# A change to a kernel

A Trainium2 kernel in raw Bass. Each change is traced through the code before it is run; then its result is given, and at the end why.

## The inputs

From the reference program:

~~~python
D_MODEL = 2048
BATCH = 1
SEQ = 256
DEPTH = 2
EPS = 1e-6
POOL_WINDOWS = (2, 4, 8, 16)
POOL_GROUPS = len(POOL_WINDOWS)
POOL_WIDTH = D_MODEL // 2
POOL_GC = POOL_WIDTH // POOL_GROUPS
DSA_HEADS = 16
DSA_HEAD_DIM = 64
DSA_WIDTH = DSA_HEADS * DSA_HEAD_DIM
IDX_HEADS = 16
IDX_DIM = 64
DSA_MAX_TOPK = 256
Q_BLOCK = 128
SWA_Q_HEADS = 32
SWA_KV_HEADS = 4
SWA_HEAD_DIM = 64
SWA_WIDTH = SWA_Q_HEADS * SWA_HEAD_DIM
WINDOW = 128
NUM_BUCKETS = 32
MAX_DISTANCE = 1024
BIAS_HEADS = 32
EVEN_SPLITS = (POOL_WIDTH, POOL_WIDTH,
               DSA_WIDTH, DSA_HEAD_DIM, DSA_HEAD_DIM,
               DSA_WIDTH,
               IDX_HEADS * IDX_DIM, IDX_DIM, IDX_HEADS)
EVEN_IN = sum(EVEN_SPLITS)
EVEN_OUT_IN = POOL_WIDTH + DSA_WIDTH
ODD_SPLITS = (SWA_WIDTH, SWA_KV_HEADS * SWA_HEAD_DIM, SWA_KV_HEADS * SWA_HEAD_DIM, SWA_WIDTH)
ODD_IN = sum(ODD_SPLITS)
DEPTH_2 = 1
N_HEADS = 8
HEAD_DIM = 128
ATTN_W = N_HEADS * HEAD_DIM
MOBA_BLOCK = 256
MOBA_TOPK = 3
LRU_CONV = 4
def setup_inputs(seed=0):
    out = dict(first_inputs(seed))
    for name, value in second_inputs(seed + 1).items():
        if name != "x":
            out[name + "_2"] = value
    return out
def setup_inputs(seed=0):
    import zlib
    import numpy as np
    out = dict(_drawn_inputs(seed))
    spreads = {}
    factors = {'even_norm': 2.721,
     'even_pool_scale': 5.976,
     'even_q_gain': 8.0,
     'even_k_gain': 8.0,
     'odd_norm': 8.0,
     'odd_q_gain': 8.0,
     'odd_k_gain': 8.0,
     'odd_sinks': 8.775,
     'norm_mix_g_2': 12.13,
     'gate_b_2': 30.915,
     'rel_table_2': 200.0,
     'lru_ba_2': 200.0,
     'lru_bx_2': 200.0,
     'norm_mlp_g_2': 110.139,
     'final_g_2': 21.78,
     'lru_conv_b_2': 64.0,
     'lru_lambda_2': 26.472,
     'w_attn_o_2': 7.786,
     'lru_conv_w_2': 8.0,
     'lru_wa_2': 8.0,
     'lru_wx_2': 8.0,
     'w_lru_o_2': 8.0}
    for name, (base, spread) in spreads.items():
        noise = np.random.default_rng([zlib.crc32(name.encode()), seed]).standard_normal(out[name].shape)
        drawn = base * np.exp(spread * noise) if base else spread * noise
        out[name] = jnp.asarray(drawn.astype(out[name].dtype))
    for name, factor in factors.items():
        out[name] = (out[name] * factor).astype(out[name].dtype)
    return out
~~~

## The kernel

This version passes the check below. Parts that the changes do not touch are left out, as marked.

~~~python
import math
from contextlib import ExitStack, contextmanager
import numpy as np
import concourse.bass as bass
from concourse import mybir
F32 = mybir.dt.float32
F32R = mybir.dt.float32r
ALU = mybir.AluOpType
ACT = mybir.ActivationFunctionType
AX_X = mybir.AxisListType.X
P = 128
T = 256
D = 2048
NT = D // P
# ... lines 15 to 18 left out
SUB = 1024
AHEAD = 4
RING = 8
# ... lines 22 to 35 left out
MIX_BLOCKS = L3_BLOCKS + 24
OUT_BLOCKS = MIX_BLOCKS + 8
# ... lines 38 to 46 left out
L2_KEYS, L2_HEADS = 8, (9, 10, 12, 13)
L3_CONV, L3_GATES, L3_LRU, L3_SC = 28, 48, 59, 48
L1_OUT_TILES = (8, 9, 10, 11, 0, 1, 2, 3, 4, 5, 6, 7, 12, 13, 14, 15)
WIDE = 512
# ... lines 51 to 56 stand in the diff
                  ("pool_scale", HALF), ("dsa_q", 1), ("dsa_k", 1), ("swa_q", 1), ("swa_k", 1),
                  ("conv_w", 4 * HALF), ("conv_b", HALF), ("ba", HALF),
                  ("bx", HALF), ("lam", HALF), ("sc_w", 3 * HALF), ("sinks", SWA_HEADS)):
    SMALL[_name] = N_SMALL
    N_SMALL += _n
class Count:
    def __init__(self, sem):
        self.sem, self.base, self.i, self.step = sem, 0, None, 0
    @property
    def value(self):
        return self.base if self.i is None else self.i * self.step + self.base
    def add(self, n=1):
        self.base += n
        return self.value
@contextmanager
def loop(eng, n, steps):
    starts = [c.base for c, _ in steps]
    with eng.Fori(0, n) as i:
        for c, step in steps:
            c.i, c.step = i, step
        yield i
    for (c, step), start in zip(steps, starts):
        assert c.base == start + step, (c.sem, c.base - start, step)
        c.base, c.i = start + n * step, None
class Attention:
    def __init__(self, heads, hd, row0, at):
        self.heads, self.hd, self.row0, self.at = heads, hd, row0, at
# ... lines 84 to 104 left out
    def place(self, u, kt):
        chunk, qt, _ = self.units[u]
# ... lines 107 to 113 left out
    def high_at(self, u):
        last = u == len(self.units) - 1
# ... lines 116 to 124 left out
BEFORE = {}
# ... lines 126 to 131 left out
def build(nc, x_in, w_in, small_in_dram, tables_in, onehot_in, const_in, final_in, gate_in, out):
    n_subs = w_in.shape[0]
    bias_rows = nc.dram_tensor("bias_rows", [DSA_HEADS + SWA_HEADS + MOBA_HEADS, ROWS], F32, kind="Internal")
    place = [-(-nc.sbuf_base // 64) * 64]
    def fixed(name, shape, dt=F32):
        t = nc.alloc_sbuf_tensor_at(name, shape, dt, offset=place[0])
        place[0] += -(-4 * int(np.prod(shape[1:])) // 32) * 32
        assert place[0] <= nc.sbuf_usable_end, (name, place[0])
        return t
    def view(name, shape, offset, dt=F32):
        return nc.alloc_sbuf_tensor_at(name, shape, dt, offset=offset)
# ... lines 143 to 148 stand in the diff
        WL = view("WL", [P, RING, SUB], ring_at, F32R)
        WH = fixed("WH", [P, AHEAD, SUB], F32R)
        h_at = place[0]
        H2 = fixed("H2", [P, NT, 2, T], F32R)
        HH, HL = H2[:, :, 0, :], H2[:, :, 1, :]
        g_at = place[0]
        G2 = fixed("G2", [P, NT, 2, T], F32R)
        GH, GL = G2[:, :, 0, :], G2[:, :, 1, :]
        s_at = place[0]
        S = fixed("S", [P, 8 * HALF, T])
# ... lines 159 to 166 left out
        pts = fixed("pts", [P, 4, 512])
# ... lines 168 to 218 left out
        MIX = view("MIX", [P, 2, D], s_at)
        SG = view("SG", [P, 2, WIDE], s_at + 4 * 16 * T)
        YT = view("YT", [P, 2, WIDE], s_at + 4 * 20 * T)
        GATE_B = [view(f"GATE_B{k}", [P, D], s_at + 4 * t * T) for k, t in enumerate((24, 56, 32))]
# ... lines 223 to 233 stand in the diff
                enumerate(((DSA, unit(6)), (SWA, unit(6)), (MOBA, unit(7))))}
        GP = ctx.enter_context(nc.psum_tensor("GP", [P, 2, 4, T], F32))
        LOG = ctx.enter_context(nc.psum_tensor("LOG", [P, 2, 512], F32))
        PT = ctx.enter_context(nc.psum_tensor("PT", [P, 4, P], F32))
        OP = ctx.enter_context(nc.psum_tensor("OP", [P, 512], F32))
        def gate_sums(gate, n):
# ... lines 240 to 245 stand in the diff
        hi_ready, lo_ready, subs_used = sem("hi_ready"), sem("lo_ready"), sem("subs_used")
        highs_used = sem("highs_used")
        psum_free, lo_taken = sem("psum_free"), sem("lo_taken")
        consts_in = sem("consts_in")
        first_left = sem("first_left")
        gain_in, small_in, sq0_ready = sem("gain_in"), sem("small_in"), sem("sq0_ready")
        x_in_sem = [sem(f"x_in{k}") for k in range(4)]
        hh_ready, hl_ready = sem("hh_ready"), sem("hl_ready")
        gh_ready, gl_ready = sem("gh_ready"), sem("gl_ready")
        sq_ready, ssq_done = sem("sq_ready"), sem("ssq_done")
        var_ready, std_ready = sem("var_ready"), sem("std_ready")
        gate_ready = sem("gate_ready")
        dve_step, pool_step, act_step = sem("dve_step"), sem("pool_step"), sem("act_step")
        consts_set = sem("consts_set")
        rows_done, rows_copied, rows_stored = sem("rows_done"), sem("rows_copied"), sem("rows_stored")
        bias_in = [sem("bias_in0"), sem("bias_in1")]
        idx_ready, idx_free, relu_used = sem("idx_ready"), sem("idx_free"), sem("relu_used")
        score_ready, score_causal = sem("score_ready"), sem("score_causal")
        log_ready, log_free = sem("log_ready"), sem("log_free")
        max_ready, p_ready = sem("max_ready"), sem("p_ready")
        pt_ready, pt_taken, pv_done = sem("pt_ready"), sem("pt_taken"), sem("pv_done")
# ... lines 267 to 273 stand in the diff
        silu1, silu2, kv_head_ready = sem("silu1"), sem("silu2"), sem("kv_head_ready")
        once = {n: sem(n) for n in (
            "va_transposed", "va_taken", "ksq1", "ksq1_summed", "q1_squared", "q1_summed",
# ... lines 277 to 283 left out
        def _(sp):
            for k in range(AHEAD):
                sp.dma_start(X[:, 4 * k:4 * k + 4, :], x_in[:, 4 * k:4 * k + 4, :]).then_inc(x_in_sem[k], 16)
                sp.dma_start(RAW[:, k, :], w_in[k]).then_inc(raw_full[k], 16)
            for k in range(AHEAD, RING):
                sp.dma_start(RAW[:, k, :], w_in[k]).then_inc(raw_full[k], 16)
            with sp.Fori(1, n_subs // RING) as i:
                for k in range(RING):
                    sp.wait_ge(subs_used, RING * i + (k + 1 - RING))
                    sp.dma_start(RAW[:, k, :], w_in[RING * i + k]).then_inc(raw_full[k], 16)
            for h in range(2):
                sp.wait_ge(out_ready, 2 * h + 1)
                sp.dma_start(out[:, h, 0:2 * WIDE], Y[:, h, 0:2 * WIDE]).then_inc(out_done, 16)
                sp.wait_ge(third_ready, h + 1)
                sp.wait_ge(out_ready, 2 * h + 2)
                sp.dma_start(out[:, h, 2 * WIDE:], Y[:, h, 2 * WIDE:]).then_inc(out_done, 16)
            sp.wait_ge(out_done, 16 * 4)
        @block.tensor
        def _(pe):
            sub, blk = Count(subs_used), Count(psum_free)
# ... lines 304 to 313 left out
            def take_sub():
                pe.wait_ge(lo_ready, sub.value + 1)
                return sub.base % AHEAD, sub.base % RING
# ... lines 317 to 323 left out
            def gemm(R2, nkt=NT, k0=0, ready=None, tiles=None, tick=None, after={}, order=range(NT)):
                ps = halves_of(open_block())
                for group in [(j,) for j in range(nkt // 4)] if ready or tiles is not None else [range(nkt // 4)]:
                    for i, j in enumerate(group):
# ... lines 328 to 330 left out
                        pe.wait_ge(hi_ready, sub.value + i + 1)
                        wh = WH[:, (sub.base + i) % AHEAD].rearrange("p (k n) -> p k n", k=4)
                        for k in range(4):
                            if tiles is not None:
                                pe.wait_ge(hl_ready, tiles + 4 * j + k + 1)
# ... lines 336 to 338 left out
                        mm.then_inc(highs_used, 1)
                        if tick and j % 2:
                            tick(j // 2)
                    for j in group:
                        wl = WL[:, take_sub()[1]].rearrange("p (k n) -> p k n", k=4)
                        for k in range(4):
                            for n in range(2):
                                mm = pe.matmul(ps[:, n, 1, :], wl[:, k, n * P:(n + 1) * P],
                                               R2[:, k0 + order[4 * j + k], 0, :], start=False,
                                               stop=(4 * j + k == nkt - 1), skip_group_check=True)
                        mm.then_inc(subs_used, 1)
                        sub.add()
                        if j in after:
# ... lines 352 to 400 stand in the diff
                    if group[0] == 0:
                        places.append(halves_of(open_block()))
                    ps = places[b]
                    for i, j in enumerate(group):
                        if b == 0:
                            pe.wait_ge(gl_ready, waits[j])
                        pe.wait_ge(hi_ready, sub.value + i + 1)
                        wh = WH[:, (sub.base + i) % AHEAD].rearrange("p (k n) -> p k n", k=4)
# ... lines 409 to 412 left out
                        mm.then_inc(highs_used, 1)
                        tick(n)
                        n += 1
                    for j in group:
                        wl = WL[:, take_sub()[1]].rearrange("p (k n) -> p k n", k=4)
# ... lines 418 to 422 left out
                        mm.then_inc(subs_used, 1)
                        sub.add()
            def gemm_pair(R2, tiles, waits, tick):
                halves, n = [], 0
                for b, pairs in ((0, range(6)), (1, range(6)), (0, (6, 7)), (1, (6, 7))):
                    if pairs[0] == 0:
                        halves.append(GP[:, open_block() % 2])
                    for j in pairs:
                        if b == 0 and j % 2 == 0:
                            pe.wait_ge(gl_ready, waits[j // 2])
                        slot, low = take_sub()
                        wh = WH[:, slot].rearrange("p (k n) -> p k n", k=2)
                        wl = WL[:, low].rearrange("p (k n) -> p k n", k=2)
# ... lines 436 to 463 left out
            def attend(a, tick, q_of, k_of, v_of):
                u0, bank0, pk0, f0, _ = BEFORE[a]
                L = LBUF[a]
                for u, d, flush in reversed(a.due(tick)):
                    chunk, qt, _ = a.units[u]
# ... lines 469 to 524 left out
            def index(n):
                if n == 0:
                    pe.wait_ge(psum_free, 5)
                if n >= 2:
                    pe.wait_ge(idx_free, n)
                qt, even = [(qt, heads) for qt in (1, 0) for heads in index_banks(qt)][n]
                nk = P * (qt + 1)
                for m, h0 in enumerate(even):
                    for b in range(2):
                        h, r = h0 + b, slice(HD * b, HD * b + HD)
                        mm = pe.matmul(LOG[:, b, m * nk:(m + 1) * nk],
                                       S[r, h // 2, qt * P:(qt + 1) * P], IKT[r, 0:nk],
                                       start=True, stop=True, skip_group_check=True)
                        if m == len(even) - 1:
                            mm.then_inc(idx_ready, 1)
# ... lines 540 to 635 left out
            def lru_gates(half):
# ... lines 637 to 642 left out
                slot, low = take_sub()
# ... lines 644 to 674 left out
            def turn(n):
                transposes([X[:, 4 * (n // 2) + k, (n % 2) * P:(n % 2 + 1) * P] for k in range(4)],
                           (psum_free, OUT_BLOCKS), xt_ready, (xt_taken, n + 1))
            turn(0)
            for n in range(1, 8):
                gemm(H2)
                turn(n)
# ... lines 682 to 691 stand in the diff
            raw = [Count(raw_full[k]) for k in range(RING)]
            var, used = Count(var_ready), Count(subs_used)
            rounds = [(sub, 16), (blk, 4), (used, 16)] + [(c, 16 * 2) for c in raw]
            def splits(n, tick=None):
                for j in range(n):
                    slot, full = sub.base % AHEAD, sub.base % RING
                    act.wait_ge(raw_full[full], raw[full].add(16))
                    if sub.i is not None or sub.base >= AHEAD:
                        act.wait_ge(highs_used, sub.value - (AHEAD - 1))
                        act.wait_ge(lo_ready, sub.value - (AHEAD - 1))
                    act.activation(WH[:, slot], RAW[:, full], ACT.Copy).then_inc(hi_ready, 1)
                    sub.add()
                    if tick:
                        tick(j)
            def block_splits(tick=None, subs=4):
                if tick:
                    for j in range(2):
                        tick(j)
                        splits(2)
                    for j in range(2, 4):
                        tick(j)
                else:
                    splits(subs)
                leave_low(subs)
            def leave_low(subs):
                act.wait_ge(subs_used, used.add(subs))
                if blk.base:
                    act.wait_ge(psum_free, blk.value)
                blk.add()
                act.activation(LO[:, :, :], halves_of(blk.base - 1)[:, :, 1, :], ACT.Copy).then_inc(lo_taken, 1)
            def wide_splits(n, tick=None):
                splits(n, tick)
                used.add(n)
                blk.add()
            def root(src, dst):
                act.wait_ge(var_ready, var.add())
                act.activation(dst, src, ACT.Sqrt).then_inc(std_ready, 1)
            def token_root():
                root(TF[:, 0:T], TF[:, T:])
            def h_hi(gain, t0, n, ready):
                act.wait_ge(*ready)
                for k in range(n):
                    act.activation(HH[:, bass.ds(t0 + k, 1), :], X[:, bass.ds(t0 + k, 1), :], ACT.Copy,
                                   scale=small[:, bass.ds(t0 + (SMALL[gain] + k), 1)]).then_inc(hh_ready, 1)
# ... lines 736 to 748 left out
            def paired_residual_blocks(gain, tick):
                wide_splits(14, tick)
                first = (psum_free, blk.value)
# ... lines 752 to 976 left out
            def gates():
                act.wait_ge(psum_free, blk.value)
# ... lines 979 to 990 left out
            def hidden_hi(t0):
                act.wait_ge(psum_free, blk.value)
                act.activation(GH[:, bass.ds(t0, 2), :], UT, ACT.Square)
                act.activation(UU, UT, ACT.Square).then_inc(gh_ready, 1)
            def take_turned(n):
                q, h = n // 2, n % 2
# ... lines 997 to 1036 stand in the diff
            hh, gh, gr, steps_n = Count(hh_ready), Count(gh_ready), Count(gate_ready), Count(dve_step)
            std, lo = Count(std_ready), Count(lo_taken)
            adds = [(sub, 16), (used, 16), (blk, 4), (steps_n, 4)]
            rounds = adds + [(lo, 4)]
            def splits(n, tick=None):
                for j in range(n):
                    low = sub.base % RING
                    dve.wait_ge(hi_ready, sub.value + 1)
                    dve.tensor_tensor(WL[:, low], RAW[:, low], WH[:, sub.base % AHEAD].bitcast(F32), ALU.subtract)\
                       .then_inc(lo_ready, 1)
                    sub.add()
                    if tick:
                        tick(j)
            def block_splits(tick):
                tick(0)
                tick(1)
                splits(2)
                tick(2)
                splits(2)
                tick(3)
            def step(ins):
                ins.then_inc(dve_step, 1)
                dve.wait_ge(dve_step, steps_n.add())
            def block_done(n):
                dve.wait_ge(subs_used, used.add(n))
# ... lines 1062 to 1086 left out
            def token_norm(n):
                rsqrt(OP[:, 0:T], D, TF[:, 0:T], TF[:, T:], rs[:, :], (ssq_done, n + 1))
# ... lines 1089 to 1110 left out
            def add_tokens(q, half=None):
                ps = block_done(8).rearrange("p (h n) t -> p h (n t)", h=2)
                for h in range(2):
                    x = XT[:, h, bass.ds(WIDE * q, WIDE)]
                    ins = dve.tensor_tensor(x, ps[:, h], x, ALU.add)
                    if half is not None and h == 0:
                        ins.then_inc(half, 1)
                ins.then_inc(psum_free, 1)
# ... lines 1119 to 1465 left out
            def mix_block(branch, q, tick=None):
# ... lines 1467 to 1476 left out
                for h in range(2):
# ... lines 1478 to 1481 left out
                    if branch:
                        if h:
                            dve.wait_ge(psum_free, blk.value)
# ... lines 1485 to 1495 left out
            for q in range(ROUNDS):
                mix_block(2, q, lambda j: mix_lo(q - 1, j // 2 - 1) if q and j in (3, 5) else None)
            residual_blocks("g_mlp")
            def hidden(t0):
                step(whole(UT))
# ... lines 1501 to 1535 stand in the diff
                rsqrt_of(n[:, 0:1], n[:, 1:2], n[:, 2:3])
                dve.sem_inc(last_rs, 1)
                dve.tensor_scalar(Y[:, h, 0:2 * WIDE], Y[:, h, 0:2 * WIDE], n[:, 2:3], None, ALU.mult)\
# ... lines 1539 to 1558 stand in the diff
            def step(ins):
                ins.then_inc(pool_step, 1)
                pool.wait_ge(pool_step, steps_n.add())
            def squares(n, ready, groups=4):
# ... lines 1563 to 1574 left out
                pool.sem_inc(sq_ready, 1)
# ... lines 1576 to 1616 left out
            pool.sem_inc(once["pooled"], 1)
            load_biases(SWA, (0, 1))
            squares(1, lambda j: (psum_free, L1_BLOCKS - (6, 4, 2, 0)[j]))
            load_biases(SWA, range(2, 8))
            squares(2, lambda j: (psum_free, L2_BLOCKS - (5, 4, 2, 0)[j]))
            load_biases(MOBA, (0, 1))
            for k, done in enumerate(((once["lru_ready"], 1), (once["lru_ready"], 1), (gl_ready, 19))):
# ... lines 1624 to 1630 stand in the diff
    large = 16 + (np.log(np.maximum(n, 1).astype(np.float32) / np.float32(16))
                  / np.float32(math.log(max_distance / 16)) * np.float32(16)).astype(np.int32)
    return np.where(n < 16, n, np.minimum(large, 31))
def shape_constants():
    onehot = np.zeros((33, 3, ROWS), np.float32)
# ... lines 1636 to 1648 left out
def blocks(w, cols, wide=256, tiles=range(NT)):
    w = w[:, cols]
    k, n = w.shape
    w = w.reshape(k // P, P, n)[list(tiles)[:k // P]]
    per = SUB // wide
    w = w.reshape(k // (per * P), per, P, n // wide, wide).transpose(3, 0, 2, 1, 4)
    return w.reshape(-1, P, SUB)
def paired(subs):
    order = [*range(6), *range(8, 14), 6, 7, 14, 15]
# ... lines 1658 to 1663 stand in the diff
    w = f["even_w_in"]
    keys = np.concatenate([w[:, 3072:3200], w[:, 5248:5328], np.zeros((D, 48), np.float32)], axis=1)
    subs = [keys.reshape(4, 4, P, 256).transpose(0, 2, 1, 3).reshape(4, P, SUB)]
    subs += [blocks(w, r(at, 1024)) for at in (4224, 2048, 0, 3200, 1024)]
    pw = f["even_pool_w"].reshape(2, 2, 2, P, 256)
# ... lines 1669 to 1681 left out
    for k, n in enumerate(("w_attn_o_2", "w_lru_o_2", "w_sc_o_2")):
        gates = blocks(w, r(8192 + D * k, D), WIDE).reshape(4, 8, P, SUB)
        outs = blocks(f[n], r(0, D), WIDE).reshape(4, 4, P, SUB)
        subs += [np.concatenate([gates, outs], axis=1).reshape(-1, P, SUB)]
# ... lines 1686 to 1692 stand in the diff
def kernel(**a):
    import concourse.bacc as bacc
    from concourse.bass_utils import run_bass_kernel_spmd
# ... lines 1696 to 1721 left out
~~~

## The check

Each version is built for the chip and then run in the instruction-level simulator with its race detector on. The run must end, and the outputs must be finite and agree with the reference within bounds. A version can fail by a data race, a semaphore race, a deadlock, NaN or inf, wrong values, a read of memory that it has not written, or a refusal by the build. The simulator fills memory that was never written with NaN and refuses most reads of bytes that still belong to an earlier tile. The race detector takes semaphore waits and drains, with what follows from them, as order. Queue order serves between TensorE's matmuls and transposes, except in the row-tile case below; on another engine it does not order a compute instruction's write after an earlier compute instruction's read, whatever the distance. It also counts as data races, when nothing orders them, two engines on one PSUM bank and 32-partition quadrant, reads included; two matmuls from different row tiles of one tiling mode into one bank and quadrant; and two Pool instructions in which different Q7 cores both read or both write the same 16 partitions, the cores being counted from each operand's start partition. A wait on an engine's compute instruction covers its earlier compute instructions. Most reads of SBUF or PSUM bytes last written under another tensor's name are refused, padding included.

## Change 1, to the kernel above

~~~diff
--- before.py
+++ after.py
@@ -51,6 +51,9 @@
 ROUNDS = D // WIDE
 LAST_SUBS = 4
 WARM = 18
+DOWN_ORDER = (0, 1, 2, 3, 6, 4, 5, 7)
+SEVEN = (2, 6)
+SUMS_READ = DOWN_ORDER.index(SEVEN[-1])
 SMALL = {}
 N_SMALL = 0
 for _name, _n in (("g_even", NT), ("g_odd", NT), ("g_mix", NT), ("g_mlp", NT),
@@ -143,6 +146,7 @@
     with ExitStack() as ctx:
         def sem(name):
             return ctx.enter_context(nc.semaphore(name))
+        x_at = place[0]
         X = fixed("X", [P, NT, T])
         ring_at = place[0]
         RAW = fixed("RAW", [P, RING, SUB])
@@ -223,11 +227,17 @@
         UT = S[:, 0:2, :]
         UU = S[:, 4:6, :]
         XT = view("XT", [P, 2, D], s_at + 4 * 32 * T)
-        GAIN = view("GAIN", [P, D], s_at + 4 * 48 * T)
+        GAIN = view("GAIN", [P, D], h_at + 4 * 16 * T)
+        TS = view("TS", [P, 2, 4, WIDE], x_at)
+        TL = view("TL", [P, 2, 4, WIDE], x_at, F32R)
+        TH = view("TH", [P, 2, 4, WIDE], s_at + 4 * 48 * T, F32R)
+        CS = view("CS", [P, 4, P], s_at + 4 * 2 * T)
+        CX = view("CX", [P, 2, 2, 4, P], s_at + 4 * 8 * T, F32R)
+        E1, E2, E3 = pts[:, 0, :], pts[:, 1, :], pts[:, 3, :]
         Y = view("Y", [P, 2, D], s_at + 4 * 16 * T)
         SQ_OUT = view("SQ_OUT", [P, 2 * ROUNDS, WIDE], h_at)
-        PART = view("PART", [P, 2, ROUNDS], s_at + 4 * 12 * T)
-        LAST_RS = view("LAST_RS", [P, 2, 4], s_at + 4 * 13 * T)
+        PART = view("PART", [P, 2, ROUNDS], s_at + 4 * 6 * T)
+        LAST_RS = view("LAST_RS", [P, 2, 4], s_at + 4 * 7 * T)
         LBUF = {a: view(f"L{n}", [P, 2, 4, T], o) for n, (a, o) in
                 enumerate(((DSA, unit(7)), (SWA, unit(5)), (MOBA, gunit(2))))}
         BBUF = {a: view(f"B{n}", [P, 2, 4, T], o) for n, (a, o) in
@@ -240,6 +250,14 @@
             if gate == 0:
                 return LOG[:, n // 2, (n % 2) * T:(n % 2 + 1) * T]
             return OP[:, (n % 2) * T:(n % 2 + 1) * T] if n >= 2 else PT[:, 2 * n:2 * n + 2, :].rearrange("p b q -> p (b q)")
+        def down_banks(half, side):
+            own = [GP[:, (half + k) % 2, 2 * n:2 * n + 2, :].rearrange("p n t -> p (n t)")
+                   for k in range(2) for n in range(2)]
+            rest = [LOG[:, 0, :], LOG[:, 1, :], PT[:, :, :].rearrange("p b q -> p (b q)"), OP[:, :]]
+            return (own, rest) if side else (rest, own)
+        def quarter(side, h, c):
+            at = WIDE * (2 * side + c)
+            return XT[:, h, at:at + WIDE]
         def halves_of(block):
             return GP[:, block % 2].rearrange("p (n h) t -> p n h t", h=2)
         raw_full = [sem(f"raw_full{k}") for k in range(RING)]
@@ -267,7 +285,10 @@
         sums_ready, p_scaled, ot_taken, gated = sem("sums_ready"), sem("p_scaled"), sem("ot_taken"), sem("gated")
         out_ready, out_done, last_squares = sem("out_ready"), sem("out_done"), sem("last_squares")
         xt_ready, xt_taken, gain_last, last_rs = sem("xt_ready"), sem("xt_taken"), sem("gain_last"), sem("last_rs")
-        half_done, half_added, third_ready = sem("half_done"), sem("half_added"), sem("third_ready")
+        third_ready = sem("third_ready")
+        cs_ready, ch_ready, cl_ready = sem("cs_ready"), sem("ch_ready"), sem("cl_ready")
+        ts_ready, th_ready, tl_ready, t_used = sem("ts_ready"), sem("th_ready"), sem("tl_ready"), sem("t_used")
+        e1_ready, acc_taken, k_done, x_done = sem("e1_ready"), sem("acc_taken"), sem("k_done"), sem("x_done")
         mix_ready, mix_turned = sem("mix_ready"), sem("mix_turned")
         gate_b_in = [sem(f"gate_b_in{k}") for k in range(3)]
         q2_squared, q2_summed, q2_taken = sem("q2_squared"), sem("q2_summed"), sem("q2_taken")
@@ -352,49 +373,123 @@
                             after[j]()
                         if tick and j % 2:
                             tick(2 + j // 2)
-            def by_token(R2=G2, n=8, k0=0, first=None, tiles=None, after={}, last=False):
+            def by_token(R2=G2, n=8, k0=0, tiles=None, after={}):
                 ps = GP[:, open_block() % 2].rearrange("p (h n) t -> p h (n t)", h=2)
                 def held(part, h, w, j, k, start=False, stop=False):
                     return pe.matmul(ps[:, h], R2[:, k0 + 2 * j + k, part, h * P:(h + 1) * P], w[:, k],
                                      start=start, stop=stop, skip_group_check=True)
-                def highs(slot, j, h, k):
-                    w = WH[:, slot].rearrange("p (k n) -> p k n", k=2)
-                    held(0, h, w, j, k, start=(j == 0 and k == 0))
-                    return held(1, h, w, j, k)
-                def lows(slot, j, h):
-                    w = WL[:, slot].rearrange("p (k n) -> p k n", k=2)
-                    for k in range(2):
-                        mm = held(0, h, w, j, k, stop=(j == n - 1 and k == 1))
-                    return mm
-                for j in range(n - LAST_SUBS if last else n):
-                    if first is not None:
-                        pe.wait_ge(gl_ready, first + j)
+                for j in range(n):
                     pe.wait_ge(hi_ready, sub.value + 1)
+                    wh = WH[:, sub.base % AHEAD].rearrange("p (k n) -> p k n", k=2)
                     for k in range(2):
                         if tiles is not None:
                             pe.wait_ge(hl_ready, tiles + 2 * j + k + 1)
                         for h in range(2):
-                            mm = highs(sub.base % AHEAD, j, h, k)
+                            held(0, h, wh, j, k, start=(j == 0 and k == 0))
+                            mm = held(1, h, wh, j, k)
                     mm.then_inc(highs_used, 1)
-                    _, low = take_sub()
+                    wl = WL[:, take_sub()[1]].rearrange("p (k n) -> p k n", k=2)
                     for h in range(2):
-                        mm = lows(low, j, h)
+                        for k in range(2):
+                            mm = held(0, h, wl, j, k, stop=(j == n - 1 and k == 1))
                     mm.then_inc(subs_used, 1)
                     sub.add()
                     if j in after:
                         after[j]()
-                if last:
-                    for h in range(2):
-                        for i in range(LAST_SUBS):
-                            j, slot, low = n - LAST_SUBS + i, (sub.base + i) % AHEAD, (sub.base + i) % RING
-                            pe.wait_ge(lo_ready, sub.value + i + 1)
+            def quads(s):
+                hs = [WH[:, (s + i) % AHEAD].rearrange("p (c n) -> p c n", c=2) for i in range(2)]
+                ls = [WL[:, (s + i) % RING].rearrange("p (c n) -> p c n", c=2) for i in range(2)]
+                return ({(0, 0): hs[0][:, 0], (1, 1): hs[0][:, 1], (1, 0): hs[1][:, 0], (0, 1): hs[1][:, 1]},
+                        {(0, 0): ls[0][:, 0], (1, 1): ls[0][:, 1], (1, 0): ls[1][:, 0], (0, 1): ls[1][:, 1]})
+            def add_to(bank, held, w, start=False, stop=False):
+                return pe.matmul(bank, held, w, start=start, stop=stop, skip_group_check=True)
+            def tile(b, k, part, h):
+                return G2[:, 2 * b + k, part, h * P:(h + 1) * P]
+            def eight_products(b, keep, start=False):
+                s = sub.base
+                wh, wl = quads(s)
+                for i, parts in enumerate((((0, 0), (1, 1)), ((1, 0), (0, 1)))):
+                    pe.wait_ge(hi_ready, s + i + 1)
+                    for k, c in parts:
+                        for h in range(2):
+                            add_to(keep[2 * h + c], tile(b, k, 0, h), wh[k, c], start=(start and i == 0))
+                            mm = add_to(keep[2 * h + c], tile(b, k, 1, h), wh[k, c])
+                    mm.then_inc(highs_used, 1)
+                for i, parts in enumerate((((0, 0), (1, 1)), ((1, 0), (0, 1)))):
+                    pe.wait_ge(lo_ready, s + i + 1)
+                    for k, c in parts:
+                        for h in range(2):
+                            mm = add_to(keep[2 * h + c], tile(b, k, 0, h), wl[k, c])
+                    mm.then_inc(subs_used, 1)
+                sub.add(2)
+            def by_output(bs, keep):
+                s, n = sub.base, len(bs)
+                both = [quads(s + 2 * i) for i in range(n)]
+                pe.wait_ge(hi_ready, s + 2 * n)
+                pe.wait_ge(lo_ready, s + 2 * n)
+                for h in range(2):
+                    for c in range(2):
+                        for b, (wh, _) in zip(bs, both):
                             for k in range(2):
-                                highs(slot, j, h, k)
-                            mm = lows(low, j, h)
-                            if h:
-                                mm.then_inc(subs_used, 1)
-                        if h == 0:
-                            mm.then_inc(half_done, 1)
+                                add_to(keep[2 * h + c], tile(b, k, 0, h), wh[k, c])
+                                mm = add_to(keep[2 * h + c], tile(b, k, 1, h), wh[k, c])
+                        if h and c:
+                            mm.then_inc(highs_used, 2 * n)
+                        for b, (_, wl) in zip(bs, both):
+                            for k in range(2):
+                                mm = add_to(keep[2 * h + c], tile(b, k, 0, h), wl[k, c], stop=(b == bs[-1] and k == 1))
+                        mm.then_inc(*((subs_used, 2 * n) if h and c else (k_done, 1)))
+                sub.add(2 * n)
+            def seven_products(g, side, j, keep, acc):
+                s, b, m = sub.base, SEVEN[j], 4 * g + 2 * side + j
+                first = j == 0
+                wh, wl = quads(s)
+                ts, tl = TH[:, m % 2], TL[:, m % 2]
+                pe.wait_ge(hi_ready, s + 2)
+                pe.wait_ge(cl_ready, 2 * g + j + 1)
+                if first:
+                    pe.wait_ge(psum_free, blk.base)
+                plain = ((acc[0], [tile(b, 0, part, 0) for part in range(2)], (0, 0), first),
+                         (keep[1], [CX[:, j, part, 3, :] for part in range(2)], (1, 1), False),
+                         (keep[0], [tile(b, 1, part, 0) for part in range(2)], (1, 0), False))
+                summed = [(bank, [CX[:, j, part, i, :] for part in range(2)], i, first)
+                          for i, bank in enumerate(acc[1:])]
+                summed.append((keep[2], [tile(b, 1, part, 1) for part in range(2)], 3, False))
+                for bank, held, at, start in plain:
+                    add_to(bank, held[0], wh[at], start=start)
+                    mm = add_to(bank, held[1], wh[at])
+                mm.then_inc(highs_used, 2)
+                pe.wait_ge(th_ready, m + 1)
+                for bank, held, i, start in summed:
+                    add_to(bank, held[0], ts[:, i, :], start=start)
+                    add_to(bank, held[1], ts[:, i, :])
+                pe.wait_ge(lo_ready, s + 2)
+                for bank, held, at, _ in plain:
+                    mm = add_to(bank, held[0], wl[at], stop=(not first and bank is acc[0]))
+                mm.then_inc(subs_used, 2)
+                pe.wait_ge(tl_ready, m + 1)
+                for bank, held, i, _ in summed:
+                    mm = add_to(bank, held[0], tl[:, i, :], stop=(not first and i < 3))
+                mm.then_inc(t_used, 1)
+                sub.add(2)
+            def down_pair(g, side):
+                keep, acc = down_banks(blk.base % 2, side)
+                n, ends = 2 * g + side, 2 if g == 3 and side else 1
+                if n:
+                    pe.wait_ge(acc_taken, n)
+                else:
+                    pe.wait_ge(xt_taken, 8)
+                for at, b in enumerate(DOWN_ORDER[:len(DOWN_ORDER) - ends]):
+                    if side == 0:
+                        pe.wait_ge(gl_ready, 28 + 8 * g + b)
+                    if b in SEVEN:
+                        seven_products(g, side, SEVEN.index(b), keep, acc)
+                    else:
+                        eight_products(b, keep, start=(at == 0))
+                if side == 0:
+                    pe.wait_ge(gl_ready, 28 + 8 * g + 7)
+                by_output(DOWN_ORDER[len(DOWN_ORDER) - ends:], keep)
+                blk.add(2)
             def gemm_two(R2, tiles, waits, tick):
                 places, n = [], 0
                 for b, group in ((0, (0, 1)), (1, (0, 1)), (0, (2,)), (1, (2,)), (0, (3,)), (1, (3,))):
@@ -682,10 +777,8 @@
             for g in range(4):
                 if g:
                     gemms(2, H2)
-                by_token(first=28 + 8 * g)
-                by_token()
-                by_token()
-                by_token(last=(g == 3))
+                for side in range(2):
+                    down_pair(g, side)
         @block.scalar
         def _(act):
             sub, blk = Count(hi_ready), Count(psum_free)
@@ -997,40 +1090,63 @@
                 act.wait_ge(xt_ready, n + 1)
                 act.activation(XT[:, h, WIDE * q:WIDE * q + WIDE].rearrange("p (b t) -> p b t", b=4), PT[:, :, :],
                                ACT.Copy).then_inc(xt_taken, 1)
-            def last_square(q, h):
+            def last_square(side, h, c):
+                q = 2 * side + c
+                act.wait_ge(x_done, 4 * side + 2 * h + c + 1)
                 act.activation(SQ_OUT[:, 2 * q + h, :], XT[:, h, WIDE * q:WIDE * q + WIDE], ACT.Square,
                                accum_out=PART[:, h, q:q + 1]).then_inc(last_squares, 1)
+            def sums_hi(g, j):
+                act.wait_ge(cs_ready, 2 * g + j + 1)
+                act.activation(CX[:, j, 0, :, :], CS[:, :, :], ACT.Copy).then_inc(ch_ready, 1)
+            def seven_splits(m):
+                splits(1)
+                slot, full = sub.base % AHEAD, sub.base % RING
+                act.wait_ge(raw_full[full], raw[full].add(16))
+                act.wait_ge(highs_used, sub.value - (AHEAD - 1))
+                act.wait_ge(lo_ready, sub.value - (AHEAD - 1))
+                act.activation(WH[:, slot, 0:WIDE], RAW[:, full, 0:WIDE], ACT.Copy).then_inc(hi_ready, 1)
+                sub.add()
+                act.wait_ge(ts_ready, m + 1)
+                if m >= 2:
+                    act.wait_ge(t_used, m - 1)
+                act.activation(TH[:, m % 2], TS[:, m % 2], ACT.Copy).then_inc(th_ready, 1)
+            def down_pair(g, side):
+                own, rest = down_banks(blk.base % 2, side)
+                for at, b in enumerate(DOWN_ORDER):
+                    if at == SUMS_READ + 2:
+                        act.wait_ge(t_used, 2 * (2 * g + side) + 2)
+                        act.activation(E1, rest[0], ACT.Copy).then_inc(e1_ready, 1)
+                    if b in SEVEN:
+                        seven_splits(4 * g + 2 * side + SEVEN.index(b))
+                    elif at >= 2:
+                        splits(2)
+                used.add(16)
+                blk.add(2)
             for g in range(4):
-                if g == 0:
-                    block_splits()
-                    token_root()
-                    hidden_hi(0)
-                    take_turned(0)
-                    for b in range(1, 8):
-                        block_splits()
-                        hidden_hi(2 * b)
+                for b in range(8):
+                    splits(4)
+                    if b - 1 in SEVEN:
+                        sums_hi(g, SEVEN.index(b - 1))
+                    leave_low(4)
+                    if g == b == 0:
+                        token_root()
+                    hidden_hi(2 * b)
+                    if g == 0:
                         take_turned(b)
-                else:
-                    with loop(act, 2, rounds) as i:
-                        for b in range(4):
-                            block_splits()
-                            hidden_hi(8 * i + 2 * b)
-                if g < 3:
-                    with loop(act, 2, [(sub, 16), (blk, 2), (used, 16)] + [(c, 16 * 2) for c in raw]):
-                        for _ in range(2):
-                            wide_splits(8)
-            for q in range(ROUNDS):
-                splits(min(8, n_subs - sub.base))
-                blk.add()
-                for h in range(2):
-                    act.wait_ge(*((psum_free, blk.value) if h else (half_added, q + 1)))
-                    last_square(q, h)
-                    if q == ROUNDS - 1:
-                        root(LAST_RS[:, h, 0:1], LAST_RS[:, h, 1:2])
-                        act.wait_ge(last_rs, h + 1)
-                        c = slice(2 * WIDE, 3 * WIDE)
-                        act.activation(Y[:, h, c], Y[:, h, c], ACT.Copy, scale=LAST_RS[:, h, 2:3])\
-                           .then_inc(third_ready, 1)
+                for side in range(2):
+                    down_pair(g, side)
+                    if g < 3 or side == 0:
+                        splits(4)
+                    if g == 3:
+                        for h in range(2):
+                            for c in range(2):
+                                last_square(side, h, c)
+                            if side:
+                                root(LAST_RS[:, h, 0:1], LAST_RS[:, h, 1:2])
+                                act.wait_ge(last_rs, h + 1)
+                                c = slice(2 * WIDE, 3 * WIDE)
+                                act.activation(Y[:, h, c], Y[:, h, c], ACT.Copy, scale=LAST_RS[:, h, 2:3])\
+                                   .then_inc(third_ready, 1)
         @block.vector
         def _(dve):
             sub, used, blk = Count(lo_ready), Count(subs_used), Count(psum_free)
@@ -1501,35 +1617,98 @@
                 dve.scalar_tensor_tensor(out=UT, in0=UT, scalar=0.0, in1=rs_of(2), op0=ALU.max, op1=ALU.mult)\
                    .then_inc(psum_free, 1)
                 g_lo(GL[:, bass.ds(t0, 2), :], UU, GH[:, bass.ds(t0, 2), :])
+            def sums_of(j):
+                x = [[UU[:, k, h * P:(h + 1) * P] for h in range(2)] for k in range(2)]
+                s1, n3, n2, m4 = (CS[:, i, :] for i in range(4))
+                dve.tensor_tensor(n3, x[0][1], x[0][0], ALU.subtract)
+                step(dve.tensor_tensor(s1, x[0][1], x[1][1], ALU.subtract))
+                step(dve.tensor_tensor(n2, x[0][0], s1, ALU.subtract))
+                dve.tensor_tensor(m4, x[1][0], n2, ALU.subtract).then_inc(cs_ready, 1)
+            def sums_lo(g, j):
+                dve.wait_ge(ch_ready, 2 * g + j + 1)
+                dve.tensor_tensor(CX[:, j, 1, :, :], CS[:, :, :], CX[:, j, 0, :, :].bitcast(F32), ALU.subtract)\
+                   .then_inc(cl_ready, 1)
+            def weight_sums(m):
+                a, b = sub.base % RING, (sub.base + 1) % RING
+                for i in range(2):
+                    dve.wait_ge(raw_full[(a, b)[i]], 16 * ((sub.base + i) // RING + 1))
+                if m >= 2:
+                    dve.wait_ge(t_used, m - 1)
+                ts = TS[:, m % 2]
+                step(dve.tensor_tensor(ts[:, 0:2, :], RAW[:, a].rearrange("p (c n) -> p c n", c=2),
+                                       RAW[:, b:b + 1, WIDE:].to_broadcast([P, 2, WIDE]), ALU.add))
+                step(dve.tensor_tensor(ts[:, 2, :], ts[:, 0, :], RAW[:, a, WIDE:], ALU.add))
+                dve.tensor_tensor(ts[:, 3, :], ts[:, 2, :], RAW[:, b, 0:WIDE], ALU.add).then_inc(ts_ready, 1)
+            def seven_splits(m):
+                splits(1)
+                low, slot = sub.base % RING, sub.base % AHEAD
+                dve.wait_ge(hi_ready, sub.value + 1)
+                dve.tensor_tensor(WL[:, low, 0:WIDE], RAW[:, low, 0:WIDE], WH[:, slot, 0:WIDE].bitcast(F32),
+                                  ALU.subtract).then_inc(lo_ready, 1)
+                sub.add()
+                dve.wait_ge(th_ready, m + 1)
+                dve.tensor_tensor(TL[:, m % 2], TS[:, m % 2], TH[:, m % 2].bitcast(F32), ALU.subtract)\
+                   .then_inc(tl_ready, 1)
+            def take_sums(n, acc):
+                x = [[quarter(n % 2, h, c) for c in range(2)] for h in range(2)]
+                dve.wait_ge(t_used, 2 * n + 2)
+                dve.tensor_tensor(x[0][0], acc[0], x[0][0], ALU.add)
+                dve.tensor_tensor(x[0][1], acc[1], x[0][1], ALU.add)
+                dve.tensor_tensor(x[1][1], acc[1], x[1][1], ALU.add)
+                dve.wait_ge(e1_ready, n + 1)
+                step(dve.tensor_tensor(E2, acc[3], E1, ALU.subtract))
+                step(dve.tensor_tensor(E3, acc[2], E2, ALU.add))
+                dve.sem_inc(acc_taken, 1)
+                dve.tensor_tensor(x[0][1], x[0][1], E2, ALU.add)
+                dve.tensor_tensor(x[1][0], x[1][0], E3, ALU.subtract)
+                step(dve.tensor_tensor(x[1][1], x[1][1], E3, ALU.add))
+            def take_output(n, keep, h, c):
+                if h and c:
+                    dve.wait_ge(subs_used, used.value)
+                else:
+                    dve.wait_ge(k_done, 3 * n + 2 * h + c + 1)
+                x = quarter(n % 2, h, c)
+                return dve.tensor_tensor(x, keep[2 * h + c], x, ALU.add)
+            def down_pair(g, side):
+                n = 2 * g + side
+                keep, acc = down_banks(blk.base % 2, side)
+                for at, b in enumerate(DOWN_ORDER):
+                    if at == SUMS_READ + 2:
+                        take_sums(n, acc)
+                    if b in SEVEN:
+                        m = 2 * n + SEVEN.index(b)
+                        weight_sums(m)
+                        seven_splits(m)
+                    elif at >= 2:
+                        splits(2)
+                used.add(16)
+                blk.add(2)
+                if g < 3 or side == 0:
+                    splits(4)
+                return keep
             for g in range(4):
-                if g == 0:
+                for b in range(8):
                     splits(4)
-                    token_norm(3)
-                    hidden(0)
-                    for b in range(1, 8):
-                        splits(4)
-                        hidden(2 * b)
-                else:
-                    with loop(dve, 2, rounds + [(gh, 4)]) as i:
-                        for b in range(4):
-                            splits(4)
-                            hidden(8 * i + 2 * b)
+                    if b - 1 in SEVEN:
+                        sums_lo(g, SEVEN.index(b - 1))
+                    if g == b == 0:
+                        token_norm(3)
+                    hidden(2 * b)
+                    if b in SEVEN:
+                        sums_of(SEVEN.index(b))
                 if g == 0:
                     dve.wait_ge(xt_taken, 2 * ROUNDS)
                 if g < 3:
-                    with loop(dve, 2, [(sub, 16), (used, 16), (blk, 2)]) as i:
-                        for b in range(2):
-                            splits(8)
-                            add_tokens(2 * i + b)
-            def last_gain(q):
-                c = slice(WIDE * q, WIDE * q + WIDE)
-                return dve.tensor_tensor(Y[:, :, c], XT[:, :, c], GAIN[:, None, c].to_broadcast([P, 2, WIDE]), ALU.mult)
-            dve.wait_ge(gain_last, 16)
+                    for side in range(2):
+                        keep = down_pair(g, side)
+                        for h in range(2):
+                            take_output(2 * g + side, keep, h, 0)
+                            take_output(2 * g + side, keep, h, 1).then_inc(psum_free, 1)
+            def gain(h, c):
+                c = slice(WIDE * c, WIDE * c + WIDE)
+                return dve.tensor_tensor(Y[:, h, c], XT[:, h, c], GAIN[:, c], ALU.mult)
             def last_norm(h):
-                c = slice(3 * WIDE, 4 * WIDE)
-                dve.wait_ge(*((psum_free, blk.value + 1) if h else (half_added, ROUNDS)))
-                step(dve.tensor_tensor(Y[:, h, c], XT[:, h, c], GAIN[:, c], ALU.mult))
-                dve.wait_ge(last_squares, 2 * ROUNDS - 1 + h)
+                dve.wait_ge(last_squares, 6 + 2 * h)
                 n = LAST_RS[:, h]
                 step(dve.tensor_reduce(n[:, 3:4], PART[:, h, :], AX_X, ALU.add))
                 dve.tensor_scalar(n[:, 0:1], n[:, 3:4], 1.0 / D, EPS, ALU.mult, ALU.add).then_inc(var_ready, 1)
@@ -1539,20 +1718,18 @@
                    .then_inc(out_ready, 1)
                 c = slice(3 * WIDE, 4 * WIDE)
                 dve.tensor_scalar(Y[:, h, c], Y[:, h, c], n[:, 2:3], None, ALU.mult).then_inc(out_ready, 1)
-            for q in range(ROUNDS - 1):
-                splits(min(8, n_subs - sub.base))
-                add_tokens(q, half_added)
-                if q:
-                    last_gain(q - 1)
-            splits(n_subs - sub.base)
-            dve.wait_ge(psum_free, blk.value)
-            step(last_gain(ROUNDS - 2))
-            for h in range(2):
-                dve.wait_ge(*((subs_used, used.value + 8) if h else (half_done, 1)))
-                x = XT[:, h, 3 * WIDE:]
-                dve.tensor_tensor(x, GP[:, blk.base % 2, 2 * h:2 * h + 2, :].rearrange("p n t -> p (n t)"), x, ALU.add)\
-                   .then_inc(psum_free if h else half_added, 1)
-                last_norm(h)
+            dve.wait_ge(gain_last, 16)
+            for side in range(2):
+                keep = down_pair(3, side)
+                for h in range(2):
+                    for c in range(2):
+                        take_output(6 + side, keep, h, c).then_inc(x_done, 1)
+                        dve.wait_ge(x_done, 4 * side + 2 * h + c + 1)
+                        if c and side == 0:
+                            dve.sem_inc(psum_free, 1)
+                        step(gain(h, 2 * side + c))
+                    if side:
+                        last_norm(h)
         @block.gpsimd
         def _(pool):
             steps_n = Count(pool_step)
@@ -1624,7 +1801,7 @@
                 pool.wait_ge(*done)
                 pool.dma_start(GATE_B[k][:, :], gate_in[k:k + 1, :].to_broadcast([P, D])).then_inc(gate_b_in[k], 16)
             squares(3, lambda j: (psum_free, MIX_BLOCKS + 2 + 2 * j))
-            pool.wait_ge(psum_free, OUT_BLOCKS)
+            pool.wait_ge(psum_free, OUT_BLOCKS + 3 * 12 + 8)
             pool.dma_start(GAIN[:, :], final_in.to_broadcast([P, D])).then_inc(gain_last, 16)
 def buckets(max_distance):
     n = np.arange(T)
@@ -1658,6 +1835,11 @@
     return subs[order]
 def two_first(subs):
     return subs[[0, 1, 4, 5, 2, 6, 3, 7, *range(8, 16)]]
+def quarters(w):
+    w = w.reshape(8, 2, P, 2, 2, WIDE)
+    subs = np.stack([np.concatenate([w[:, 0, :, :, 0], w[:, 1, :, :, 1]], axis=-1),
+                     np.concatenate([w[:, 1, :, :, 0], w[:, 0, :, :, 1]], axis=-1)])
+    return subs.transpose(3, 1, 0, 2, 4)[:, list(DOWN_ORDER)].reshape(-1, P, SUB)
 def weight_stream(a):
     f = {n: np.asarray(v, np.float32)[0] for n, v in a.items() if np.ndim(v) > 2}
     r = lambda at, n: slice(at, at + n)
@@ -1686,7 +1868,7 @@
     subs += [blocks(f["w_out_2"], r(0, D))]
     up = blocks(f["w_mlp_up_2"], r(0, 4 * D)).reshape(4, 32, P, SUB)
     for g in range(4):
-        subs += [up[g], blocks(f["w_mlp_down_2"][D * g:D * g + D], r(0, D), WIDE)]
+        subs += [up[g], quarters(f["w_mlp_down_2"][D * g:D * g + D])]
     return np.concatenate(subs, axis=0)
 def tiles(v):
     return np.asarray(v, np.float32).reshape(-1, P).T
~~~

### Trace

1. The hunks in order.
- Constants: `DOWN_ORDER`, `SEVEN = (2, 6)`, and `SUMS_READ` = index of 6 = 4.
- Views: `TS`/`TL` over `X`; `TH` on S tiles 48 to 63; `CS` on tiles 2 and 3; `CX` on 8 to 15; `E1`/`E2`/`E3` on `pts`. `GAIN` moves into H2, and `PART`/`LAST_RS` move to tiles 6 and 7.
- Helpers: `down_banks` gives two sets of four PSUM banks, GP's four and LOG, LOG, PT, OP. `quarter` slices XT.
- Semaphores: `half_done` and `half_added` go; `cs_ready` through `x_done` come.
- PE: `by_token` loses `first`/`last`; the down projection becomes `down_pair`, with eight products for most tile pairs and seven for b = 2 and 6.
- ACT: `sums_hi`, `seven_splits` and the `E1` copy are added; squares wait on `x_done`.
- DVE: `sums_of`, `weight_sums`, `take_sums` and `take_output` are added, with a new final norm.
- Pool: the GAIN DMA waits later. Host: `quarters` reorders the down weights.

2. Does the seven-product algebra hold? Write A11 = x[0][0], A12 = x[1][0], A21 = x[0][1], A22 = x[1][1]. `CS` holds s1 = A21-A22, n3 = A21-A11, n2 = A11-A21+A22, m4 = A12-n2. The `TS` slots are B11+B12, B22+B12, B11+B12+B22, and that plus B21. For C12, acc1 + (acc3 - acc0) + m4·B22 has B11 coefficient 0, B12 coefficient A11 and B22 coefficient A12. For C21, A22·ts3 - acc2 - acc3 + acc0 leaves A21·B11 + A22·B21. For C22, acc1 + acc2 + acc3 - acc0 leaves A21·B12 + A22·B22. The packing in `quarters`, (k0,c0)|(k1,c1) then (k1,c0)|(k0,c1), agrees with `quads`. The values are right.

3. Are the split counts short? ACT does 32 in the up phase, then 12 + 4 on each side, without the last 4 at g = 3 side 1: 64·3 + 60 = 252 of 256. The removed `splits(min(8, n_subs - sub.base))` shows that the passing stream already runs ahead of its blocks. A lead of four subs accounts for the difference and also covers `at` 0 and 1, which split nothing. The start of that lead lies in left-out lines.

4. Can WH or the ring deadlock? For the last pair, `by_output` takes four subs at once and waits `hi_ready, s + 4`. AHEAD is 4, and each of those splits needs only the sub four earlier, whose `highs_used` comes from finished pairs. The slots suffice. `weight_sums` at sub s waits on `raw_full`; the DMA for s+1 needs `subs_used` s-6, which PE reaches without this DVE work.

5. Do the in-place buffers race? At m = 2, DVE rewrites `TS[:, 0]` after `t_used` 1, which follows PE's last read of `TL[:, 0]` for m = 0. ACT rewrites `TH[:, 0]` after the same value. `TL` replaces `TS` only after `th_ready, m + 1`, when ACT has read `TS`. RAW is summed before `seven_splits` overwrites it as WL. The unsplit half of the second sub is B12, which `plain` never uses. Names agree at each read.

6. Can `UU` or `CS` be overwritten early? ACT's next `hidden_hi` waits for a `psum_free` raised by a later DVE instruction than `sums_of`, so the reads of `UU` are covered. `CS` is rewritten at b = 6, after `sums_lo` at b = 3 waited for `ch_ready`; `hidden` contains `step` waits between, which order DVE's own read before its write.

7. Space and GAIN: SQ_OUT takes H2 bytes 0 to 16 KiB, and GAIN takes 16 to 24 KiB. The DMA waits for OUT_BLOCKS + 44 frees, that is three groups of 12 and the eighth up block of g = 3, after the last read of H2. DVE raises that count before it waits on `gain_last`.

8. Which banks does each engine hold in the first down pair? Side 0 has keep = LOG0, LOG1, PT, OP and acc = the four GP banks. PE's second seven-product is at = 4, and it raises `t_used` to 2. At at = 6, ACT runs `act.wait_ge(t_used, 2 * (2 * g + side) + 2)`, value 2, then `act.activation(E1, rest[0], ACT.Copy)`. ACT unpacks `own, rest = down_banks(...)`, and the function returns (keep, acc), so `rest[0]` is acc[0].

9. What does DVE do at the same trip? `take_sums(0, acc)` runs `dve.wait_ge(t_used, 2 * n + 2)`, also 2, then `dve.tensor_tensor(x[0][0], acc[0], x[0][0], ALU.add)`. That reads acc[0], all 512 columns on all 128 partitions. `dve.wait_ge(e1_ready, n + 1)` stands three instructions later. Is anything else ordering the two reads?

10. From ACT to DVE: the E1 copy's own signal is `e1_ready`, awaited after DVE's read. DVE's earlier `hi_ready` waits concern splits that ACT issued before E1. From DVE to ACT: ACT's last waits before E1 are `highs_used`, `lo_ready` at sub-3, and `t_used`; all precede DVE's `take_sums`. Neither engine is held for the other. The Trainium skill's PSUM page says that two engines on the same bank and quadrant collide, ScalarE reads against VectorE reads included. The check counts it as a data race.

11. Does it recur? At n = 1, acc is LOG0, LOG1, PT, OP, and both engines wait for `t_used` 4 and read LOG0. At n = 7 both wait for 16. It occurs in all eight pairs, whatever the half parity. DVE's reads of acc[1] do not collide with E1, which lies in another bank; acc[3] and acc[2] come after `e1_ready`.

12. Other PSUM handoffs: side 1's keep is the GP banks, guarded by `acc_taken` 1, raised after the E3 `step` and after `e1_ready`. Side 1's acc waits `psum_free, blk.base`, raised twice by side 0's outputs. `k_done` gains three per pair, matching `3 * n + 2 * h + c + 1`; the fourth output uses `subs_used`.

13. Increments such as `then_inc(highs_used, 2)` on a matmul differ from the usual 1. The printed lines do not show the builder refusing them, so no verdict rests there. Arithmetic, slots and counts hold. The fault that is present on every schedule is the unordered pair of reads of acc[0] by ACT and DVE in the first down pair, so the forecast is a data race by PSUM bank conflict.

Verdict before the run: it fails with a data race (chance of passing: 4 in 100).

### Result

The version failed with a data race.

~~~text
PsumBankConflict: PSUM bank conflict (core 0): Activation READ(GP) and the earlier DVE READ(GP) both use PSUM bank 2, partitions 0-31, and nothing orders them: the earlier instruction is DVE instruction #1461 and engine Activation is only synchronized with DVE instructions through #1458.
Prior Instruction I-20260 : DVE TensorTensor wait:S[t_used]>=2 out=[dt.float32@XT_109_set:[[4096, 128], [1, 512]]] in=[dt.float32@GP_set+1024:[[2048, 128], [1, 512]], dt.float32@XT_109_set:[[4096, 128], [1, 512]]] op=AluOpType.add 
Current Instruction I-16141 : ACT Activation wait:S[t_used]>=2 out=[dt.float32@pts_63_set:[[2048, 128], [1, 512]]] in=[dt.float32@GP_set+1024:[[2048, 128], [1, 512]], 0, 1, 0] func=ActivationFunctionType.Copy  update:S[e1_ready]++1
~~~

## Trying a fix

Steps 8 to 10 found it: `PsumBankConflict` on GP bank 2 is DVE's `acc[0]` add (#1461) against ACT's `E1` copy, both behind `t_used` 2. The add must follow `e1_ready`. Step 5's RAW handoff has a like gap: DVE's last sum reads RAW[b], which WL overwrites unordered.

~~~diff
--- before.py
+++ after.py
@@ -1643,4 +1643,5 @@
                 splits(1)
                 low, slot = sub.base % RING, sub.base % AHEAD
+                dve.wait_ge(ts_ready, m + 1)
                 dve.wait_ge(hi_ready, sub.value + 1)
                 dve.tensor_tensor(WL[:, low, 0:WIDE], RAW[:, low, 0:WIDE], WH[:, slot, 0:WIDE].bitcast(F32),
@@ -1653,8 +1654,8 @@
                 x = [[quarter(n % 2, h, c) for c in range(2)] for h in range(2)]
                 dve.wait_ge(t_used, 2 * n + 2)
-                dve.tensor_tensor(x[0][0], acc[0], x[0][0], ALU.add)
                 dve.tensor_tensor(x[0][1], acc[1], x[0][1], ALU.add)
                 dve.tensor_tensor(x[1][1], acc[1], x[1][1], ALU.add)
                 dve.wait_ge(e1_ready, n + 1)
+                dve.tensor_tensor(x[0][0], acc[0], x[0][0], ALU.add)
                 step(dve.tensor_tensor(E2, acc[3], E1, ALU.subtract))
                 step(dve.tensor_tensor(E3, acc[2], E2, ALU.add))
~~~

ACT's copy of `acc[0]` now ends before DVE reads that bank, in all eight pairs, and ACT's wait needs nothing from this `take_sums`, so no cycle arises. The E2 `step` still covers the moved add. The `ts_ready` wait is on DVE's own earlier instruction and orders its RAW read before the WL write. Counts and space stay. The remaining risk is a fault in the later pairs, the final norm or left-out lines that the early stop hid. Chance of passing: 77 in 100.

The patched version passed the check.

The patched version passed, which bears out moving the `acc[0]` add; it was not run on a chip. That hunk cures the bank race and gives up only that add's overlap with ACT's copy. Moving the `e1_ready` wait above all three adds would also serve. The `ts_ready` wait orders a write after an earlier read on DVE, which by the check's rule queue order does not order, and the printed lines show no other wait that does. No run showed that it was needed: the failing run passed "RAW[b], which WL overwrites unordered" in two seven-products and reported nothing there. No run tested it alone.

## Why change 1 failed

The deciding rule is the check's: two engines on one bank and quadrant need an order, reads included. PE's shared signal releases both readers and orders neither against the other. Before the change ACT's part of the down projection read no PSUM; DVE alone took the sums, through `add_tokens` and, for the last quarter, through its own adds from GP.

A chip is exposed too: the Trainium skill's PSUM page measured ScalarE-read against VectorE-read on one bank and quadrant raising `PSUM_COLLISION`, with colliding reads mostly returning wrong data. The overlap in this kernel on a chip was not run.

The trace in hindsight. Steps 8 to 10 decided it, and the message and the code bear them out. Recounted: 64·3 + 60 = 252, 3·12 + 8 = 44, and `t_used` 4 and 16 for n = 1 and 7 all hold.

Step 3 rested on left-out lines for the four-sub lead, and step 13 left the increments of 2 open. The patched version keeps both and passed, which settles them for the check. Step 5 took program order on DVE for enough where it says that RAW is summed before it is overwritten. It did not examine DVE's read of `RAW[:, b, 0:WIDE]` for ts[3], which carries no `step` before DVE overwrites those bytes as WL. The patched version adds a wait there, so its pass does not say whether the check would have accepted every such handoff without it. The failing run reported none before it stopped.

To carry over. When one engine copies a PSUM bank out so that another can combine it, check that every direct access of the second engine to that bank is ordered with the copy, by its wait on the copy, by a wait of the copying engine on it, or by what follows from other waits and drains. A shared wait on the producer does not order two readers, and reads by two engines on one bank and quadrant collide.
